# Two modulated attention layers, each followed by product-key expert feed-forward

A Trainium2 kernel in raw Bass, and a series of changes to it. Each change is traced through the code, then its result is given.

SP streams weight chunks into the four slots of `raw`; `split_hi` on ACT and `split_lo` split each chunk except those of `ada` into a high and a low float32r half, and PE sums three products per tile in PSUM. Each layer normalises `x`, projects, attends, projects out, and then picks 16 experts per head from product-key scores in `choose` on DVE. `build` turns the choices into a gate matrix, whose pieces ACT leaves in the arena at `A_WCH` and SP stores to `wdram`; for `experts`, SP reads it back four keys at a time with `gates`. One arena is reused by every phase, and `w_more`, two additional split pairs for the expert chunks, lies over its columns 4096 to 12287. Counting semaphores such as `hi_done`, `lo_done`, `split_used`, `w_evac` and `w_out` order the engines.

## The inputs

The reference program's inputs, by name, type and shape:

~~~text
x: float32 [1, 256, 1024]
c: float32 [1, 1024]
ctx: float32 [1, 256, 1024]
c_ctx: float32 [1024]
l0_ada_w: float32 [1024, 6144]
l0_ada_b: float32 [6144]
l0_norm1: float32 [1024]
l0_norm2: float32 [1024]
l0_w_in: float32 [1024, 2560]
l0_w_out: float32 [1024, 1024]
l0_pool_w: float32 [4, 64, 64]
l0_pool_scale: float32 [256]
l0_diff_qnorm: float32 [64]
l0_diff_knorm: float32 [64]
l0_lambda_q1: float32 [64]
l0_lambda_k1: float32 [64]
l0_lambda_q2: float32 [64]
l0_lambda_k2: float32 [64]
l0_diff_subln: float32 [128]
l0_peer_wq: float32 [1024, 2048]
l0_peer_keys: float32 [8, 2, 128, 128]
l0_peer_u: float32 [16384, 1024]
l0_peer_v: float32 [16384, 1024]
l1_ada_w: float32 [1024, 6144]
l1_ada_b: float32 [6144]
l1_norm1: float32 [1024]
l1_norm2: float32 [1024]
l1_w_in: float32 [1024, 2304]
l1_w_out: float32 [1024, 1024]
l1_gqa_qnorm: float32 [64]
l1_gqa_knorm: float32 [64]
l1_na_qnorm: float32 [64]
l1_na_knorm: float32 [64]
l1_na_rpb: float32 [8, 15, 31]
l1_peer_wq: float32 [1024, 2048]
l1_peer_keys: float32 [8, 2, 128, 128]
l1_peer_u: float32 [16384, 1024]
l1_peer_v: float32 [16384, 1024]
~~~

## The kernel

This version passes the check below. Parts that the changes do not touch are left out, as marked.

~~~python
from contextlib import ExitStack
import numpy as np
import concourse.bass as bass
from concourse import mybir
F32 = mybir.dt.float32
F32R = mybir.dt.float32r
U32 = mybir.dt.uint32
ALU = mybir.AluOpType
ACT = mybir.ActivationFunctionType
AX_X = mybir.AxisListType.X
ds = bass.ds
P = 128
D = 1024
KT = D // P
NCTX, NLAT = 256, 256
NT = NCTX + NLAT
HD = 64
EPS = 1e-6
LAM_INIT = 0.2
HEADS = 8
KEYS = 128
TOPK = 16
NEG = -3.0e38
CW = 256
CHUNK = KT * CW
RAW = 4
ADA_CH = 6 * D // CW
IN_CH = (10, 9)
OUT_CH = D // CW
WQ_CH = HEADS
PEER_CH = 128
GROUPS = PEER_CH // 2
PARTS = [("ada", 0, ADA_CH), ("in", 0, IN_CH[0]), ("out", 0, OUT_CH), ("wq", 0, WQ_CH), ("peer", 0, PEER_CH),
         ("in", 1, IN_CH[1]), ("out", 1, OUT_CH), ("wq", 1, WQ_CH), ("peer", 1, PEER_CH)]
ADA_BODY = ADA_CH // 2
ADA_ROUNDS = 4 * (1 + ADA_CH // HEADS) // RAW
ADA_HEAD = ADA_CH // HEADS
N0, M0, KIND = {}, {}, []
_m = 0
for _what, _l, _k in PARTS:
    N0[_what, _l], M0[_what, _l] = len(KIND), _m
    for _j in range(_k):
        KIND.append((_what, _l, _j))
# ... lines 44 to 46 left out
N_CHUNKS = len(KIND)
N_OF_M = [n for n, k in enumerate(KIND) if k[0] != "ada"]
N_OF_ADA = [[n for n, k in enumerate(KIND) if k[:2] == ("ada", l)] for l in range(2)]
SMALL_SIZES = [("c", KT * 2), ("ada_b", 2 * 48), ("norm", 4 * KT), ("gain", 6), ("subln", 1), ("pscale", 2),
               ("poolw", 2 * HD), ("lam", 4), ("ident", P), ("blockones", P), ("rotT", P), ("iota", P),
               ("ones", P), ("namask", 64), ("eps", 2)]
SMALL, _at = {}, 0
for _n, _w in SMALL_SIZES:
    SMALL[_n] = (_at, _at + _w)
    _at += _w
SMALL_W = _at
ARENA = 18432
A_Q, A_K0, A_V0, A_U, A_YP = 0, 3072, 6144, 9216, 10240
A_K1, A_V1, A_BIAS = 2048, 4608, 7168
A_CS, A_TMP, A_POOLM = 11264, 11776, 15872
A_QJ, A_KEYS, A_REP, A_CAND, A_CREP, A_EQ = 0, 1024, 3072, 3584, 4608, 5632
A_SMALL, A_IDXG, A_IDXT = 7680, 8704, 10240
A_WCH, A_ONEHOT = 0, 11776
A_WG, A_W2, A_ACC, A_GE, A_PT = 0, 4096, 12288, 16384, 17408
A_EQ1 = 16384
A_WIDE, B_NARROW = 3, 4
N_CAND = A_WIDE * TOPK + (TOPK - A_WIDE) * B_NARROW
TL = 32
NA_COLS, GRID_W = 16, 64
TILES = {
    0: [("q", True, 0, False)] * 6 + [("k", True, 1, False)] * 6,
    1: [("q", True, 2, True)] * 4 + [("q", False, 4, True)] * 4 + [("k", True, 3, False)] + [("k", False, 5, False)] * 4,
}
VUNITS = {
    0: [(6, 0, 256, 0, False), (7, 0, 256, 256, False), (8, 0, 256, 512, False), (9, 0, 256, 0, True)],
    1: [(6, 128, 128, 0, False), (7, 0, 256, 128, False), (8, 0, 256, 384, False)],
}
UNITS, DONE = {}, {}
_post = _v = 0
for _l in range(2):
    for _c in range(IN_CH[_l]):
# ... lines 83 to 85 left out
        for _w, _j in _units:
            for _tt in range(1 if _w == "t" else 4):
                if (_w, _j) == _units[-1] and _tt == (0 if _w == "t" else 3):
                    DONE[_l, _w, _j, _tt] = ("split_used", M0["in", _l] + _c + 1)
                elif _w == "t":
                    _post += 1
# ... lines 92 to 95 left out
class Steps:
    def __init__(self, sem):
        self.sem, self.n = sem, 0
    def inc(self):
        self.n += 1
        return self.sem, 1
    def restart(self):
        self.n = 0
def backbone(nc, xT, small, stream, poolm, cs, bias, keys, out):
    with ExitStack() as ctx:
        def sb(name, shape, dt=F32):
            return ctx.enter_context(nc.sbuf_tensor(name, shape, dt))
        sems = {}
        def sem(name):
            if name not in sems:
                sems[name] = ctx.enter_context(nc.semaphore(name))
            return sems[name]
        wdram = nc.dram_tensor("gate_matrix", (P, NT // TL, KEYS, TL), F32, kind="Internal").ap()
        x = sb("x", [P, KT, NT])
        h_hi = sb("h_hi", [P, KT, NT], F32R)
        h_lo = sb("h_lo", [P, KT, NT], F32R)
        raw = sb("raw", [P, RAW, CHUNK])
        w_hi = sb("w_hi", [P, 2, CHUNK], F32R)
        w_lo = sb("w_lo", [P, 2, CHUNK], F32R)
        p_hi = sb("p_hi", [P, 4, NT], F32R)
        p_lo = sb("p_lo", [P, 4, NT], F32R)
        sm = sb("sm", [P, SMALL_W])
        mod = sb("mod", [P, 2, 48, 2])
        gainmod = sb("gainmod", [P, 4, KT, 2])
        silu_c = sb("silu_c", [P, KT, 2])
        lamv = sb("lamv", [P, 8])
        sub8 = sb("sub8", [P, 1])
        ada_row = sb("ada_row", [2, 2, CW])
        stats = sb("stats", [P, 2, 8])
        gate = sb("gate", [P, 1])
        sub_ss = sb("sub_ss", [P, 24])[:]
        sub_dev = sb("sub_dev", [P, 24])[:]
        arena_at = (nc.sbuf_base + 31) // 32 * 32
        arena = sb("arena", [P, ARENA])
        w_more = nc.alloc_sbuf_tensor_at("w_more", [P, 4, CHUNK], F32R, offset=arena_at + 4 * A_W2)
        bank = [ctx.enter_context(nc.psum_tensor(f"bank{i}", [P, 512], F32)) for i in range(8)]
        def view(at, *shape):
            n = int(np.prod(shape))
            v = arena[:, at:at + n]
            if len(shape) == 2:
                v = v.rearrange("p (a b) -> p a b", a=shape[0])
            elif len(shape) == 3:
                v = v.rearrange("p (a b c) -> p a b c", a=shape[0], b=shape[1])
            return v
        def small_of(name, a=0, b=None):
            lo, hi = SMALL[name]
            return sm[:, lo + a:(hi if b is None else lo + b)]
        ident, blockones, rotT, iota, ones = (small_of(n) for n in ("ident", "blockones", "rotT", "iota", "ones"))
        c_in = small_of("c").rearrange("p (a s) -> p a s", s=2)
        rw = [raw[:, s, :].rearrange("p (k n) -> p k n", k=KT) for s in range(RAW)]
        wsplit = [(w_hi[:, s, :], w_lo[:, s, :]) for s in range(2)]
        wsplit += [(w_more[:, 2 * s, :], w_more[:, 2 * s + 1, :]) for s in range(2)]
        wk = [tuple(w.rearrange("p (k n) -> p k n", k=KT) for w in pair) for pair in wsplit]
        tmp = [view(A_TMP + 512 * i, 512) for i in range(8)]
        sq, qg, std = tmp[0:2], tmp[2:4], tmp[4:6]
        t1, t2 = [tmp[6][:, 0:256], tmp[6][:, 256:512]], [tmp[7][:, 0:256], tmp[7][:, 256:512]]
        cos_sin = view(A_CS, 2, NLAT)
        q_of = {0: view(A_Q, 6, NT), 1: view(A_Q, 8, NLAT)}
        k_of = {0: view(A_K0, 6, NT), 1: view(A_K1, 5, NT)}
        v_of = {0: view(A_V0, 4, 768), 1: view(A_V1, 4, 640)}
        u_tok, y_pool, pool_m = view(A_U, 4, 256), view(A_YP, 2, NT), view(A_POOLM, 4, 2, 256)
        na_bias = view(A_BIAS, 16, 256)
        STREAMS = ((0, NCTX, NT), (1, 0, NCTX))
        def streams(c0):
            return [s for s in STREAMS if s[1] >= c0]
        def first_col(l, peer):
            return NCTX if l == 1 else 0
        def slot_of(m):
            for l in range(2):
                if 0 <= m - M0["peer", l] < PEER_CH:
                    return m % 2 + 2 * ((m - M0["peer", l]) // 2 % 2)
            return m % 2
        def chunk_ready(eng, n, i=0):
            eng.wait_ge(sem(f"raw_ready{n % RAW}"), i * 16 + 16 * (n // RAW + 1))
        def split_hi(act, m, i=0, per=0, rounds=None):
            chunk_ready(act, N_OF_M[m], i * (per // RAW if rounds is None else rounds))
            back = 4 if any(2 <= m - M0["peer", l] < PEER_CH for l in range(2)) else 2
            if m >= back:
                act.wait_ge(sem("split_used"), i * per + (m - back + 1))
            act.activation(wsplit[slot_of(m)][0], raw[:, N_OF_M[m] % RAW, :], ACT.Copy).then_inc(sem("hi_done"), 1)
        def split_lo(eng, m, i=0, per=0):
            eng.wait_ge(sem("hi_done"), i * per + (m + 1))
            hi, lo = wsplit[slot_of(m)]
            eng.tensor_tensor(lo, raw[:, N_OF_M[m] % RAW, :], hi, ALU.subtract).then_inc(sem(f"lo_done{m % 2}"), 1)
        def lo_ready(eng, m, i=0, per=0):
            eng.wait_ge(sem(f"lo_done{m % 2}"), i * (per // 2) + (m // 2 + 1))
        def split_ready(pe, m, i=0, per=0):
            lo_ready(pe, m, i, per)
        def mm3(pe, dst, pairs):
            last = None
            for k, ((ah, al), (bh, bl)) in enumerate(pairs):
                pe.matmul(dst, ah, bh, start=(k == 0), stop=False)
                pe.matmul(dst, al, bh, start=False, stop=False)
                last = pe.matmul(dst, ah, bl, start=False, stop=(k == len(pairs) - 1))
            return last
        def feature_tile(pe, dst, slot, col, c0, come=None):
            for k in range(KT):
                if come is not None:
                    pe.wait_ge(sem(come[0]), come[1] + k + 1)
                ah, al = (w[:, k, col:col + P] for w in wk[slot])
                pe.matmul(dst, ah, h_hi[:, k, c0:NT], start=(k == 0), stop=False)
                pe.matmul(dst, al, h_hi[:, k, c0:NT], start=False, stop=False)
                last = pe.matmul(dst, ah, h_lo[:, k, c0:NT], start=False, stop=(k == KT - 1))
            return last
        def norm_t(kt):
            return tmp[3 + kt % 3]
        def mixer_out(l, kt):
            if l == 1:
                return q_of[1][:, kt, :]
            return y_pool[:, kt, :] if kt < 2 else q_of[0][:, kt - 2, :]
        def masks(ntt):
            return [[view(at + 1024 * a, 64, TOPK)[:, 0:ntt * TOPK, :] for a in range(2)] for at in (A_EQ, A_EQ1)]
        def indices(b):
            return view(A_SMALL + 704 + 128 * b, 128).bitcast(U32).rearrange("p (t s k) -> p t s k", t=4, s=2)
        def attention_units(l):
            if l == 0:
                return [(h, c, NT if c >= NCTX else NCTX, h, (P * h,), None)
                        for h in range(6) for c in (NCTX, NCTX + P, 0, P)]
            units = [(j, c, NT, 0, (0, HD), None) for j in range(4) for c in (0, P)]
            return units + [(4 + j, P * b, NT, 1 + j, (P + P * j, P + P * j + HD), (4 * j + b, 4 * j + 2 + b))
                            for j in range(4) for b in range(2)]
        block = ctx.enter_context(nc.Block())
        @block.sync
        def _(sp):
            def raw_free(n, i=0, per=0):
                what, l, j = KIND[n - RAW]
                if what == "ada":
                    sp.wait_ge(sem("ada_used"), i * per + (ADA_CH * l + j + 1))
                else:
                    lo_ready(sp, M0[what, l] + j, i, per)
            def load(n, i=0, per=0):
                if n >= RAW:
                    raw_free(n, i, per)
                src = stream[n] if isinstance(i, int) else stream[ds(i * per + n, 1)].rearrange("a p n -> (a p) n")
                sp.dma_start(raw[:, n % RAW, :], src).then_inc(sem(f"raw_ready{n % RAW}"), 16)
            sp.dma_start(sm[:], small).then_inc(sem("small_in"), 16)
            sp.dma_start(x[:], xT).then_inc(sem("x_in"), 16)
            for n in range(RAW):
                load(n)
            sp.dma_start(view(A_CS, 2 * NLAT), cs).then_inc(sem("cs_in0"), 16)
            sp.dma_start(view(A_POOLM, 2048), poolm).then_inc(sem("poolm_in"), 16)
            with sp.Fori(0, ADA_CH // RAW - 1) as i:
                for k in range(RAW):
                    load(RAW + k, i, RAW)
            wq0 = N0["wq", 0]
            for n in range(ADA_CH, wq0 + 1):
                load(n)
            for h in range(HEADS):
                load(wq0 + (1 + ADA_HEAD) * (h + 1))
                for k in range(ADA_HEAD):
                    load(wq0 + (1 + ADA_HEAD) * h + 1 + k)
            def peer(l):
                n0 = N0["peer", l]
                tokens = NT - first_col(l, True)
                for n in range(n0 if l else n0 + 1, n0 + RAW):
                    load(n)
                with sp.Fori(0, tokens // (2 * TL)) as i:
                    for c in range(2):
                        sp.wait_ge(sem(f"w_evac{l}"), i * 16 + (4 + 8 * c + 8))
                        sp.dma_start(wdram[:, ds(i * 2 + c, 1)].rearrange("p a b c -> p (a b c)"),
                                     view(A_WCH + 4096 * c, 4096)).then_inc(sem(f"w_out{l}_{c}"), 16)
                load(n0 + RAW)
                for c in range(2):
                    sp.wait_ge(sem(f"w_out{l}_{c}"), 16 + 16 * (tokens // (2 * TL)))
                def gates(w, b):
                    ntc = tokens // TL
                    sp.dma_start(view(A_WG + 2048 * b, 16, 4 * TL)[:, 0:ntc, :],
                                 wdram[:, 0:ntc, ds(w * 4, 4), :].rearrange("p a b c -> p a (b c)"))\
                      .then_inc(sem(f"w_in{l}_{b}"), 16)
                gates(0, 0)
                gates(1, 1)
                with sp.Fori(0, GROUPS // 4 - 1) as i:
                    for half in range(2):
                        for k in range(4):
                            load(n0 + RAW + 1 + 4 * half + k, i, 8)
                        sp.wait_ge(sem(f"pm_done{l}"), i * 8 + (2 + 4 * half + 4))
                        gates(i * 2 + (2 + half), half)
                for n in range(n0 + PEER_CH - 3, n0 + PEER_CH):
                    load(n)
            peer(0)
            for n in range(N0["in", 1], N0["peer", 1]):
                load(n)
            peer(1)
            for half in range(2):
                tiles = slice(KT // 2 * half, KT // 2 * (half + 1))
                sp.wait_ge(sem("x_done"), KT + KT // 2 * (half + 1))
                sp.dma_start(out[:, tiles, :], x[:, tiles, NCTX:NT]).then_inc(sem("out_done"), 16)
            sp.wait_ge(sem("out_done"), 32)
        @block.tensor
        def _(pe):
            def ada_chunk(l, c, i, rounds):
                n = N_OF_ADA[l][c]
                row = bank[6 if c % 2 else 4][0:2, 0:CW]
                chunk_ready(pe, n, i * rounds)
                pe.wait_ge(sem(f"row_evac{l}"), i * ADA_BODY + (c + 1))
                for kt in range(KT):
                    last = pe.matmul(row, silu_c[:, kt, :], rw[n % RAW][:, kt, :], start=(kt == 0), stop=(kt == KT - 1))
                last.then_inc(sem("ada_used"), 1)
            def ada_turn(l, c, i):
                if c == 0:
                    pe.wait_ge(sem(f"mod_evac{l}"), i + 1)
                pe.wait_ge(sem(f"row_evac{l}"), i * ADA_BODY + (c + 3))
                for half in range(2):
                    last = pe.matmul(bank[7][:, 4 * c + 2 * half:4 * c + 2 * half + 2],
                                     ada_row[0:2, c % 2, half * P:half * P + P], ident[0:2, 0:2], start=True, stop=True)
                last.then_inc(sem(f"mod_turned{l}"), 1)
            def ada(l):
                pe.wait_ge(sem("silu_done"), 1)
                pe.sem_inc(sem(f"mod_turned{l}"), 2)
                with pe.Fori(0, 2) as i:
                    ada_chunk(l, 0, i, ADA_BODY // RAW)
                    for c in range(1, ADA_BODY):
                        ada_chunk(l, c, i, ADA_BODY // RAW)
                        ada_turn(l, c - 1, i)
                    ada_turn(l, ADA_BODY - 1, i)
            def norm(q):
                c0 = 0 if q < 3 else NCTX
                if q == 2:
                    pe.wait_ge(sem("x_done"), 6)
                for kt in range(KT):
                    pe.wait_ge(sem("nsq"), KT * q + kt + 1)
                    pe.matmul(bank[5][:, c0:NT], ones, sq[kt % 2][:, c0:NT], start=(kt == 0),
                              stop=(kt == KT - 1)).then_inc(sem("nsq_used"), 1)
            def project(l):
# ... lines 325 to 340 left out
                for c in range(IN_CH[l]):
                    m = m0 + c
                    split_ready(pe, m)
                    for what, j in UNITS[l, c]:
# ... lines 345 to 354 left out
                        else:
# ... lines 356 to 358 left out
                            for tt in range(4):
# ... lines 360 to 363 left out
                                last = mm3(pe, bank[6 + tt % 2][:, 0:width],
                                           [((h_hi[:, k, tok], h_lo[:, k, tok]),
                                             (wk[m % 2][0][:, k, col:col + width], wk[m % 2][1][:, k, col:col + width]))
                                            for k in range(KT)])
                                last.then_inc(sem(DONE[l, "v", j, tt][0]), 1)
            def pool():
                pe.wait_ge(sem("v_evac"), 16)
# ... lines 371 to 472 left out
                    def query(j):
                        if j % 2 == 0:
                            split_ready(pe, m0 + j // 2, i, 4)
                        pe.wait_ge(sem(f"qj_done{l}"), i * 8 + (j + 1))
                        last = feature_tile(pe, bank[j % 2][:, 0:tokens], (m0 + j // 2) % 2, P * (j % 2), c0,
                                            ("nlo", KT * (2 * l + 1)) if j == 0 else None)
                        last.then_inc(sem("split_used" if j % 2 else f"qj_in{l}"), 1)
# ... lines 480 to 487 left out
                    def ada_of(h):
                        for c in range(ADA_HEAD * h, ADA_HEAD * h + ADA_HEAD):
                            ada_chunk(1, c, i, ADA_ROUNDS)
                            if c:
                                ada_turn(1, c - 1, i)
# ... lines 493 to 501 left out
            def turn_choices(l):
                ntt = (NT - first_col(l, True)) // P
                idxg = view(A_IDXG, 3, 4, P)
                pe.wait_ge(sem(f"chosen{l}"), HEADS)
                for a in range(3):
                    for tt in range(ntt):
                        last = pe.transpose(bank[4 + a][:, tt * P:tt * P + P], idxg[:, a, tt, :], ident)
                    last.then_inc(sem("choices_turned"), 1)
            def build(l):
                tokens = NT - first_col(l, True)
                oh = view(A_ONEHOT, 4, 8, P)
                with pe.Fori(0, tokens // (2 * TL)) as i:
                    for b in range(16):
                        pe.wait_ge(sem(f"oh_gated{l}"), i * 16 + (b + 1))
                        pe.wait_ge(sem(f"w_evac{l}"), i * 16 + (b + 1))
                        for t in range(4):
                            last = pe.matmul(bank[4 + b % 4][:, t * P:t * P + P], oh[:, b % 4, t, :],
# ... lines 519 to 530 left out
            def experts(l):
                c0 = first_col(l, True)
                T = NT - c0
                m0 = M0["peer", l]
                pe.wait_ge(sem(f"w_evac{l}"), 4 + T // 4)
                def down(m, g, i, mi):
                    split_ready(pe, m, mi, 8)
# ... lines 538 to 557 left out
            pe.wait_ge(sem("lam_prod"), 1)
            pe.matmul(bank[6][:, 0:2], ones[0:HD, :], lamv[0:HD, 0:2], start=True, stop=True).then_inc(sem("lam_dot"), 1)
            norm(0)
            ada(0)
# ... lines 562 to 580 left out
        def _(act):
            eps1, eps64 = small_of("eps", 0, 1), small_of("eps", 1, 2)
            def row(l, c, i):
                act.wait_ge(sem("ada_used"), i * ADA_BODY + (ADA_CH * l + c + 1))
                act.wait_ge(sem(f"mod_turned{l}"), i * ADA_BODY + (c + 1))
                act.activation(ada_row[0:2, c % 2, :], bank[6 if c % 2 else 4][0:2, 0:CW], ACT.Copy)\
                   .then_inc(sem(f"row_evac{l}"), 1)
            def deviation_all(q):
                c0, l, rstd = (0 if q < 3 else NCTX), q // 2, tmp[2]
                if q == 2:
                    act.wait_ge(sem("split_used"), M0["in", 1])
                for kt in range(KT):
                    if kt >= 2:
# ... lines 594 to 602 left out
            def norm(q):
                c0, l, part = (0 if q < 3 else NCTX), q // 2, 3 * (q % 2)
                for kt in range(KT):
                    act.wait_ge(sem("nt"), KT * q + kt + 1)
                    for s, lo, hi in streams(c0):
                        last = act.activation(h_hi[:, kt, lo:hi], norm_t(kt)[:, lo:hi], ACT.Identity,
                                              bias=mod[:, l, part * KT + kt, s:s + 1])
                    last.then_inc(sem("nhi"), 1)
# ... lines 611 to 649 left out
            def pool():
                for pr in range(2):
                    act.wait_ge(sem("pool_mean"), pr + 1)
                    act.activation(y_pool[:, pr, :], bank[6 + pr][:], ACT.Copy).then_inc(sem("pool_evac"), 1)
                for pr in range(2):
                    act.wait_ge(sem("pool_y"), pr + 1)
                    act.activation(y_pool[:, pr, :], bank[4 + pr][:], ACT.Identity,
                                   scale=small_of("pscale", pr, pr + 1)).then_inc(sem("pool_evac"), 1)
            def attention(l):
# ... lines 659 to 677 left out
                def squares(u):
                    j, qc = units[u][:2]
                    act.wait_ge(sem("heads_evac"), u + 1)
                    at = 4 * j + qc // P
                    act.activation(h_hi[:, j, qc:qc + P], q_of[0][:, j, qc:qc + P], ACT.Square,
                                   accum_out=sub_ss[:, at:at + 1]).then_inc(sem("sub_sq"), 1)
                exps(0)
                for u in range(len(units)):
# ... lines 686 to 709 left out
            def project_out(l):
                for c in range(OUT_CH):
                    split_hi(act, M0["out", l] + c + 1)
                act.sem_inc(sem(f"qj_done{l}"), 2)
# ... lines 714 to 718 left out
                def exps(h, i):
                    gd = view(A_SMALL + 576 + 64 * (h % 2), 64)
                    act.wait_ge(sem(f"gd_done{l}"), i * 4 + (h + 1))
                    act.activation(gd[:, 0:tokens // P * TOPK], gd[:, 0:tokens // P * TOPK], ACT.Exp)\
                       .then_inc(sem(f"gexp_done{l}"), 1)
# ... lines 724 to 747 left out
            def turn_choices(l):
# ... lines 749 to 754 left out
                if l == 0:
                    split_hi(act, M0["peer", l] + 1)
            def build(l):
                tokens = NT - first_col(l, True)
                act.sem_inc(sem(f"w_evac{l}"), 4)
                for c in range(2):
                    act.sem_inc(sem(f"w_out{l}_{c}"), 16)
                with act.Fori(0, tokens // (2 * TL)) as i:
                    for b in range(16):
                        c = b // 8
                        if b % 8 == 0:
                            act.wait_ge(sem(f"w_out{l}_{c}"), i * 16 + 16)
                        act.wait_ge(sem(f"w_done{l}"), i * 16 + (b + 1 + 4))
                        piece = view(A_WCH + 4096 * c, KEYS, TL)[:, :, 4 * (b % 8):4 * (b % 8) + 4]
                        act.activation(piece.rearrange("p n t -> p t n"),
                                       bank[4 + b % 4][:].rearrange("p (t n) -> p t n", t=4), ACT.Copy)\
                           .then_inc(sem(f"w_evac{l}"), 1)
            def experts(l):
                T = NT - first_col(l, True)
                m0 = M0["peer", l]
                ge, pt = view(A_GE, 2, NT), view(A_PT, 2, NT)
                def gelu(e, i):
                    if e % 2:
                        act.wait_ge(sem("split_used"), i * 8 + (m0 + max(e - 2, 0) + 1))
                    else:
                        act.wait_ge(sem(f"h_done{l}"), i * 4 + (e // 2 + 1))
                    act.wait_ge(sem(f"pm_done{l}"), i * 8 + (e + 1))
                    act.activation(ge[:, e % 2, 0:T], bank[e % 4][:, 0:T], ACT.Gelu).then_inc(sem(f"ge_done{l}"), 1)
                    act.wait_ge(sem(f"pm_done{l}"), i * 8 + (e + 3))
                    act.wait_ge(sem("split_used"), i * 8 + (m0 - 1 + 2 * (e // 2)))
                    act.activation(p_hi[:, e % 4, 0:T], pt[:, e % 2, 0:T], ACT.Copy).then_inc(sem(f"phi_done{l}"), 1)
                def step(g, i):
                    if not (isinstance(i, int) and g > 1):
                        split_hi(act, m0 + 4 + 2 * g, i, 8)
                    gelu(2 * g + 2, i)
                    if not (isinstance(i, int) and g > 1):
                        split_hi(act, m0 + 5 + 2 * g, i, 8)
                    gelu(2 * g + 3, i)
                gelu(0, 0)
                for c in range(2):
                    act.wait_ge(sem(f"w_out{l}_{c}"), 16 + 16 * (T // (2 * TL)))
                split_hi(act, m0 + 2)
                gelu(1, 0)
                split_hi(act, m0 + 3)
                with act.Fori(0, GROUPS // 4 - 1) as i:
                    for g in range(4):
                        step(g, i)
                for g in range(3):
                    step(g, GROUPS // 4 - 1)
                if l == 0:
                    split_hi(act, M0["in", 1])
            act.wait_ge(sem("small_in"), 16)
            act.activation(silu_c[:], c_in, ACT.Silu).then_inc(sem("silu_done"), 1)
            act.wait_ge(sem("lam_dot"), 1)
            act.activation(lamv[:, 2:4], bank[6][:, 0:2], ACT.Exp).then_inc(sem("lam_exp"), 1)
            act.wait_ge(sem("x_in"), 16)
            deviation_all(0)
            act.sem_inc(sem("row_evac0"), 2)
            with act.Fori(0, 2) as i:
                for c in range(ADA_BODY):
                    row(0, c, i)
            split_hi(act, 0)
            for l in range(2):
                if l:
# ... lines 819 to 833 left out
        def _(dve):
            st = Steps(sem("dve_step"))
            def settle():
                dve.wait_ge(st.sem, st.n)
            def modulation(l, i):
                n = 2 * ADA_BODY
                dve.wait_ge(sem(f"mod_turned{l}"), i * ADA_BODY + (ADA_BODY + 2))
                adab = small_of("ada_b", 48 * l, 48 * l + 48)[:, ds(i * n, n)]
                dve.tensor_tensor(mod[:, l, ds(i * n, n), :], bank[7][:, 0:2 * n].rearrange("p (j s) -> p j s", s=2),
                                  adab.rearrange("p (j s) -> p j s", s=1).broadcast_to([P, n, 2]),
                                  ALU.add).then_inc(sem(f"mod_evac{l}"), 1)
# ... lines 845 to 853 left out
            def inverse_deviation(q):
                c0, rstd = (0 if q < 3 else NCTX), tmp[2]
                dve.wait_ge(sem("nstd"), q + 1)
                dve.reciprocal(rstd[:, c0:NT], rstd[:, c0:NT]).then_inc(*st.inc())
                settle()
            def norm(q):
                c0, l, part, rstd = (0 if q < 3 else NCTX), q // 2, 3 * (q % 2), tmp[2]
                def low(kt):
                    dve.wait_ge(sem("nhi"), KT * q + kt + 1)
                    for s, lo, hi in streams(c0):
                        last = dve.scalar_tensor_tensor(h_lo[:, kt, lo:hi], norm_t(kt)[:, lo:hi],
                                                        mod[:, l, part * KT + kt, s:s + 1], h_hi[:, kt, lo:hi],
                                                        ALU.add, ALU.subtract)
                    last.then_inc(sem("nlo"), 1)
# ... lines 868 to 881 left out
                def finish(j):
                    kind, rope, _, lat = tiles[j]
                    g, b, c0 = 13 * l + j - l, j % 2, NCTX if lat else 0
                    slot = sum(t[0] == kind for t in tiles[:j])
                    dst = (q_of if kind == "q" else k_of)[l][:, slot, :]
                    dlat = dst[:, 0:NLAT] if lat and l == 1 else dst[:, NCTX:NT]
                    dve.wait_ge(sem("post_std"), g + 1)
                    dve.reciprocal(std[b][:, c0:NT], std[b][:, c0:NT]).then_inc(*st.inc())
                    dve.wait_ge(sem("post_rot"), g + 1)
                    if rope:
                        dve.tensor_tensor(t1[b], qg[b][:, NCTX:NT], cos_sin[:, 0, :], ALU.mult).then_inc(*st.inc())
                        dve.tensor_tensor(t2[b], bank[4 + b][:, 0:NLAT], cos_sin[:, 1, :], ALU.mult).then_inc(*st.inc())
                        settle()
                        dve.tensor_tensor(t1[b], t1[b], t2[b], ALU.add).then_inc(*st.inc())
                        if not lat:
                            dve.tensor_tensor(dst[:, 0:NCTX], qg[b][:, 0:NCTX], std[b][:, 0:NCTX], ALU.mult)
                        settle()
                        dve.tensor_tensor(dlat, t1[b], std[b][:, NCTX:NT], ALU.mult).then_inc(sem("post_done"), 1)
                    else:
                        settle()
                        width = NT - c0
                        dve.tensor_tensor(dst[:, 0:width], qg[b][:, c0:NT], std[b][:, c0:NT],
                                          ALU.mult).then_inc(sem("post_done"), 1)
# ... lines 905 to 946 left out
                def heads(u):
                    j, qc = units[u][:2]
                    dve.wait_ge(sem("heads_done"), base + u + 1)
                    dve.tensor_copy(q_of[l][:, j, qc:qc + P], bank[6 + u % 2][:, 0:P]).then_inc(sem("heads_evac"), 1)
# ... lines 951 to 959 left out
            def mixed(l):
# ... lines 961 to 969 left out
                if l == 0:
# ... lines 971 to 973 left out
                    for h in range(6):
                        if h >= 2:
                            dve.wait_ge(sem("sub_turned"), h - 1)
                        for qt in range(4):
                            at = 4 * h + qt
                            last = dve.tensor_scalar(sq[h % 2][:, P * qt:P * qt + P], ident, sub_dev[:, at:at + 1],
                                                     None, ALU.mult)
                        last.then_inc(sem("sub_diag"), 1)
# ... lines 982 to 986 left out
                    low(7)
                    return
                for kt in range(KT):
                    low(kt)
            def residual(src, l, part, dt, c0):
                for s, lo, hi in streams(c0):
                    last = dve.scalar_tensor_tensor(x[:, dt, lo:hi], src(lo, hi),
                                                    mod[:, l, part * KT + dt, s:s + 1], x[:, dt, lo:hi], ALU.mult, ALU.add)
                return last
            def project_out(l):
                c0 = first_col(l, True)
                for c in range(OUT_CH):
                    if c + 1 < OUT_CH:
                        split_lo(dve, M0["out", l] + c + 1)
                    for dt in (2 * c, 2 * c + 1):
                        if dt % 2:
                            dve.wait_ge(sem("split_used"), M0["out", l] + c + 1)
                        else:
                            dve.wait_ge(sem("out_in"), 4 * l + c + 1)
                        residual(lambda lo, hi: bank[2 + dt % 2][:, lo:hi], l, 2, dt, c0).then_inc(sem("out_evac"), 1)
            def choose(l):
                tokens = NT - first_col(l, True)
                ntt = tokens // P
                m0 = M0["wq", l]
                rep, cand, crep = view(A_REP, 4, KEYS), view(A_CAND, 4, N_CAND), view(A_CREP, 4, N_CAND)
                eq = masks(ntt)
                sv = view(A_SMALL, 4, 2, TOPK)
                tv = view(A_SMALL + 256, 4, TOPK)
                tp = view(A_SMALL + 320, 64).bitcast(U32).rearrange("p (t k) -> p t k", t=4)
                pab = [view(A_SMALL + 384 + 64 * a, 64).bitcast(U32) for a in range(2)]
                gsum = view(A_SMALL + 512, 4)
                gd = [view(A_SMALL + 576 + 64 * b, 4, TOPK)[:, 0:ntt, :] for b in range(2)]
                idxg = view(A_IDXG, 3, 4, P)
                ts = Steps(sem(f"tk_step{l}"))
                def top16(src, again, vals, idxs, after_reads=None):
                    for tt in range(ntt):
                        dve.max(vals(tt)[:, 0:8], src(tt)).then_inc(*ts.inc())
                    dve.wait_ge(ts.sem, ts.n)
                    for tt in range(ntt):
                        dve.max_index(idxs(tt)[:, 0:8], vals(tt)[:, 0:8], src(tt)).then_inc(*ts.inc())
                        dve.match_replace(again(tt), vals(tt)[:, 0:8], src(tt), NEG).then_inc(*ts.inc())
                    dve.wait_ge(ts.sem, ts.n)
                    for tt in range(ntt):
                        last = dve.max(vals(tt)[:, 8:16], again(tt)).then_inc(*ts.inc())
                    if after_reads is not None:
                        dve.tensor_copy(gate[:], ones[:, 0:1]).then_inc(after_reads, 1)
                    dve.wait_ge(ts.sem, ts.n)
                    for tt in range(ntt):
                        dve.max_index(idxs(tt)[:, 8:16], vals(tt)[:, 8:16], again(tt)).then_inc(*ts.inc())
                def finish(h, i):
                    g, col = gd[h % 2], ds(i * 64 + TOPK * h, TOPK)
                    dve.wait_ge(sem(f"gexp_done{l}"), i * 4 + (h + 1))
                    dve.tensor_reduce(gsum[:, 0:ntt], g, AX_X, ALU.add).then_inc(*ts.inc())
                    dve.wait_ge(sem(f"picked{l}"), i * 4 + (h + 1))
                    for a in range(2):
                        dve.tensor_reduce(idxg[:, a, 0:ntt, col], eq[h % 2][a].rearrange("p (t k) a -> p t k a", t=ntt),
                                          AX_X, ALU.add)
                    dve.wait_ge(ts.sem, ts.n)
                    dve.reciprocal(gsum[:, 0:ntt], gsum[:, 0:ntt]).then_inc(*ts.inc())
                    dve.wait_ge(ts.sem, ts.n)
                    dve.tensor_tensor(idxg[:, 2, 0:ntt, col], g,
                                      gsum[:, 0:ntt].rearrange("p (t k) -> p t k", k=1)
                                      .broadcast_to([P, ntt, TOPK]), ALU.mult).then_inc(sem(f"chosen{l}"), 1)
                dve.sem_inc(sem(f"sc_free{l}"), 2)
                if l == 0:
                    dve.sem_inc(sem("mod_evac1"), 1)
                with dve.Fori(0, 2) as i:
                    dve.sem_clear(ts.sem)
                    ts.restart()
                    for h in range(4):
                        for p in range(2):
                            j = 2 * h + p
                            dve.wait_ge(sem(f"sc_done{l}"), i * 8 + (j + 1 + 2))
                            dve.tensor_copy(gate[:], ones[:, 0:1])
                            top16(lambda tt: bank[2 + p][:, tt * P:tt * P + P], lambda tt: rep[:, tt, :],
                                  lambda tt: sv[:, tt, p, :], lambda tt: indices(h % 2)[:, tt, p, :], sem(f"sc_free{l}"))
                            dve.wait_ge(ts.sem, ts.n)
                            if h and not p:
                                finish(h - 1, i)
                        for a0, na, nb, at in ((0, A_WIDE, TOPK, 0), (A_WIDE, TOPK - A_WIDE, B_NARROW, A_WIDE * TOPK)):
                            dve.tensor_tensor(cand[:, 0:ntt, at:at + na * nb].rearrange("p t (a b) -> p t a b", b=nb),
                                              sv[:, 0:ntt, 0, a0:a0 + na].rearrange("p t (a b) -> p t a b", b=1)
                                              .broadcast_to([P, ntt, na, nb]),
                                              sv[:, 0:ntt, 1, 0:nb].rearrange("p t (a b) -> p t a b", a=1)
                                              .broadcast_to([P, ntt, na, nb]), ALU.add).then_inc(*ts.inc())
                        dve.wait_ge(ts.sem, ts.n)
                        top16(lambda tt: cand[:, tt, :], lambda tt: crep[:, tt, :], lambda tt: tv[:, tt, :],
                              lambda tt: tp[:, tt, :])
                        dve.wait_ge(ts.sem, ts.n)
                        dve.tensor_tensor(gd[h % 2], tv[:, 0:ntt, :], tv[:, 0:ntt, 0:1].broadcast_to([P, ntt, TOPK]),
                                          ALU.subtract).then_inc(sem(f"gd_done{l}"), 1)
                        tpf = tp[:, 0:ntt, :].rearrange("p t k -> p (t k)")
                        pa, pb = (w[:, 0:ntt * TOPK] for w in pab)
                        dve.tensor_scalar(pa, tpf, 2, None, ALU.logical_shift_right).then_inc(*ts.inc())
                        dve.wait_ge(ts.sem, ts.n)
                        step = TOPK - B_NARROW
                        dve.tensor_scalar(pa, pa, A_WIDE * TOPK // 4, step, ALU.max, ALU.mult).then_inc(*ts.inc())
                        dve.wait_ge(ts.sem, ts.n)
                        dve.scalar_tensor_tensor(tpf, pa, -step * A_WIDE * TOPK // 4, tpf, ALU.add,
                                                 ALU.add).then_inc(*ts.inc())
                        dve.wait_ge(ts.sem, ts.n)
                        dve.tensor_scalar(pa, tpf, 4, None, ALU.logical_shift_right).then_inc(*ts.inc())
                        dve.tensor_scalar(pb, tpf, 15, None, ALU.bitwise_and).then_inc(*ts.inc())
                        dve.wait_ge(ts.sem, ts.n)
                        index = indices(h % 2)[:, 0:ntt]
                        dve.tensor_copy(index.bitcast(F32), index)
# ... lines 1093 to 1101 left out
            def build(l):
# ... lines 1103 to 1105 left out
                with dve.Fori(0, tokens // (2 * TL)) as i:
                    for b in range(16):
                        dve.wait_ge(sem(f"w_done{l}"), i * 16 + (b + 1))
                        at = idxt[:, 0:2, ds(i * (2 * TL) + 4 * b, 4)].rearrange("p s (t n) -> p s t n", n=1)
                        dve.tensor_tensor(oh[:, b % 4].rearrange("p (s t) n -> p s t n", s=2),
                                          iota.rearrange("p (s t n) -> p s t n", s=1, t=1).broadcast_to([P, 2, 4, P]),
                                          at.broadcast_to([P, 2, 4, P]), ALU.is_equal).then_inc(sem(f"onehots{l}"), 1)
                dve.wait_ge(sem(f"w_done{l}"), 4 + tokens // 4)
            def experts(l):
                c0 = first_col(l, True)
                T = NT - c0
# ... lines 1117 to 1127 left out
                def step(g, i):
                    if not (isinstance(i, int) and g > 1):
                        split_lo(dve, m0 + 4 + 2 * g, i, 8)
                    dve.wait_ge(done, i * 32 + (8 * g + 4))
                    add(g, i, range(KT), m0 + 2 + 2 * g)
# ... lines 1133 to 1140 left out
                for dt in range(KT + 1):
                    if dt < KT:
                        add(3, r, [dt], m0 + 2 + 5)
                    if dt:
                        dve.wait_ge(done, 32 * r + 24 + 4 + dt)
                        residual(lambda lo, hi: acc[:, dt - 1, lo - c0:hi - c0], l, 5, dt - 1, c0).then_inc(sem("x_done"), 1)
                if l == 0:
                    split_lo(dve, M0["in", 1])
# ... lines 1149 to 1179 left out
        def _(pool):
            def load_keys(l):
                pool.wait_ge(sem("ylo"), KT * (l + 1))
                pool.dma_start(view(A_KEYS, 2048), keys[l]).then_inc(sem(f"keys_in{l}"), 16)
# ... lines 1184 to 1217 left out
            def experts(l):
                T = NT - first_col(l, True)
# ... lines 1220 to 1253 left out
            experts(0)
            pool.wait_ge(sem("split_used"), M0["in", 1])
            pool.dma_start(view(A_CS, 2 * NLAT), cs).then_inc(sem("cs_in1"), 16)
            pool.dma_start(view(A_BIAS, 4096), bias).then_inc(sem("bias_in"), 16)
# ... lines 1258 to 1291 left out
def chunks_of(w):
    n = w.shape[1] // CW
    return w.reshape(KT, P, n, CW).transpose(2, 1, 0, 3).reshape(n, P, CHUNK)
def pair_heads(w, axis):
    order = np.concatenate([np.arange(h * HD, h * HD + HD) for j in range(4) for h in (j, j + 4)])
    return np.take(w, order, axis)
# ... lines 1298 to 1363 left out
def kernel(**inputs):
# ... lines 1365 to 1368 left out
    args = {k: nc.dram_tensor(k, v.shape, F32, kind="ExternalInput").ap() for k, v in arrays.items()}
    out = nc.dram_tensor("y", (P, KT, NLAT), F32, kind="ExternalOutput").ap()
# ... lines 1371 to 1375 left out
~~~

## The check

Each version is built for the chip and then run in the instruction-level simulator with its race detector on. The run must end, and the outputs must be finite and agree with the reference within bounds. A version can fail by a data race (a PSUM bank conflict among them), a semaphore race, a deadlock, NaN or inf, wrong values, a read of memory that it has not written, or a refusal by the build. The simulator fills memory that was never written with NaN and refuses most reads of bytes that still belong to an earlier tile.

## Change 1, to the kernel above

~~~diff
--- before.py
+++ after.py
@@ -149,7 +149,7 @@
         c_in = small_of("c").rearrange("p (a s) -> p a s", s=2)
         rw = [raw[:, s, :].rearrange("p (k n) -> p k n", k=KT) for s in range(RAW)]
         wsplit = [(w_hi[:, s, :], w_lo[:, s, :]) for s in range(2)]
-        wsplit += [(w_more[:, 2 * s, :], w_more[:, 2 * s + 1, :]) for s in range(2)]
+        wsplit += [(w_more[:, 2 * s, :], w_more[:, 2 * s + 1, :]) for s in (1, 0)]
         wk = [tuple(w.rearrange("p (k n) -> p k n", k=KT) for w in pair) for pair in wsplit]
         tmp = [view(A_TMP + 512 * i, 512) for i in range(8)]
         sq, qg, std = tmp[0:2], tmp[2:4], tmp[4:6]
@@ -167,8 +167,9 @@
             return NCTX if l == 1 else 0
         def slot_of(m):
             for l in range(2):
-                if 0 <= m - M0["peer", l] < PEER_CH:
-                    return m % 2 + 2 * ((m - M0["peer", l]) // 2 % 2)
+                k = m - M0["peer", l]
+                if 0 <= k < PEER_CH and k // 2 % 2:
+                    return 2 + k % 2
             return m % 2
         def chunk_ready(eng, n, i=0):
             eng.wait_ge(sem(f"raw_ready{n % RAW}"), i * 16 + 16 * (n // RAW + 1))
@@ -254,21 +255,31 @@
                 tokens = NT - first_col(l, True)
                 for n in range(n0 if l else n0 + 1, n0 + RAW):
                     load(n)
-                with sp.Fori(0, tokens // (2 * TL)) as i:
-                    for c in range(2):
-                        sp.wait_ge(sem(f"w_evac{l}"), i * 16 + (4 + 8 * c + 8))
-                        sp.dma_start(wdram[:, ds(i * 2 + c, 1)].rearrange("p a b c -> p (a b c)"),
-                                     view(A_WCH + 4096 * c, 4096)).then_inc(sem(f"w_out{l}_{c}"), 16)
-                load(n0 + RAW)
-                for c in range(2):
-                    sp.wait_ge(sem(f"w_out{l}_{c}"), 16 + 16 * (tokens // (2 * TL)))
+                def piece_out(c, i):
+                    sp.wait_ge(sem(f"w_evac{l}"), i * 16 + (4 + 8 * c + 8))
+                    sp.dma_start(wdram[:, ds(i * 2 + c, 1)].rearrange("p a b c -> p (a b c)"),
+                                 view(A_WCH + 4096 * c, 4096)).then_inc(sem(f"w_out{l}_{c}"), 16)
                 def gates(w, b):
                     ntc = tokens // TL
                     sp.dma_start(view(A_WG + 2048 * b, 16, 4 * TL)[:, 0:ntc, :],
                                  wdram[:, 0:ntc, ds(w * 4, 4), :].rearrange("p a b c -> p a (b c)"))\
                       .then_inc(sem(f"w_in{l}_{b}"), 16)
+                rounds = tokens // (2 * TL)
+                with sp.Fori(0, rounds - 1) as i:
+                    for c in range(2):
+                        piece_out(c, i)
+                load(n0 + RAW)
+                piece_out(0, rounds - 1)
+                last, held = wdram[:, 2 * rounds - 1], view(A_WCH + 4096, KEYS, TL)
+                sp.wait_ge(sem(f"w_evac{l}"), 16 * rounds + 4)
+                sp.dma_start(last[:, 0:8], held[:, 0:8, :]).then_inc(sem(f"w_head{l}"), 16)
+                sp.wait_ge(sem(f"w_head{l}"), 16)
+                sp.wait_ge(sem(f"w_out{l}_0"), 16 * rounds + 16)
+                sp.wait_ge(sem(f"w_out{l}_1"), 16 * rounds)
                 gates(0, 0)
+                sp.dma_start(last[:, 8:KEYS], held[:, 8:KEYS, :]).then_inc(sem(f"w_out{l}_1"), 16)
                 gates(1, 1)
+                sp.wait_ge(sem(f"w_out{l}_1"), 16 * rounds + 16)
                 with sp.Fori(0, GROUPS // 4 - 1) as i:
                     for half in range(2):
                         for k in range(4):
~~~

The change exchanges the two w_more slots, rewrites slot_of, and stores the last gate piece in two parts, loading gates(0, 0) and gates(1, 1) before the second part has been waited for. Two things are to be checked: whether every wdram row those two loads read has landed by then, and whether ACT's waits on w_out{l}_1 still keep the splits into w_more behind both reads of held.

`gates(0, 0)` reads key rows 0..3 and `gates(1, 1)` rows 4..7 of all `ntc` blocks, 16 in layer 0 and 8 in layer 1, which is twice `rounds`. Even blocks: ACT's 16 plus `rounds` stores make the awaited 16 * rounds + 16 on `w_out{l}_0`. Odd blocks but the last: 16 plus `rounds - 1` stores make the awaited 16 * rounds on `w_out{l}_1`. Rows 0..7 of the last block are awaited on `w_head{l}`. The second part writes rows 8..127 from columns 4352..8191, while both loads write within columns 0..4095, so every row they read has landed.

ACT waits for `w_out{l}_1` at 144 in layer 0 and 80 in layer 1. Without the second part the count ends at 128 or 64. The Trainium skill's DMA page says the full 16 means all data landed, and no other store on that semaphore is then in flight. SP issues the second part only after `w_head{l}` shows 16, so the first read of `held` is over too. The splits of `m0 + 2` and `m0 + 3` both stand behind that wait, and `split_lo` follows through `hi_done`. Both functions take the slot from `slot_of`, which still gives expert chunks m and m + 4 one slot, as `back` assumes.

Verdict: it passes the check.

Result: the version passed the check.

## Change 2, on top of change 1

~~~diff
--- before.py
+++ after.py
@@ -170,6 +170,7 @@
                 k = m - M0["peer", l]
                 if 0 <= k < PEER_CH and k // 2 % 2:
                     return 2 + k % 2
+            return m % 2 + 2 * ((m - M0["peer", l]) // 2 % 2)
             return m % 2
         def chunk_ready(eng, n, i=0):
             eng.wait_ge(sem(f"raw_ready{n % RAW}"), i * 16 + 16 * (n // RAW + 1))
@@ -802,10 +803,11 @@
                         split_hi(act, m0 + 5 + 2 * g, i, 8)
                     gelu(2 * g + 3, i)
                 gelu(0, 0)
+                split_hi(act, m0 + 2)
+                gelu(1, 0)
+                act.wait_ge(sem(f"w_head{l}"), 16)
                 for c in range(2):
                     act.wait_ge(sem(f"w_out{l}_{c}"), 16 + 16 * (T // (2 * TL)))
-                split_hi(act, m0 + 2)
-                gelu(1, 0)
                 split_hi(act, m0 + 3)
                 with act.Fori(0, GROUPS // 4 - 1) as i:
                     for g in range(4):
~~~

The change adds a return after the loop of slot_of, and in ACT's experts moves split_hi of m0 + 2 and gelu(1, 0) ahead of the w_out waits, adding a wait on w_head. Two things are to be checked: whether the arena columns of that split's slot are free before the w_out waits, and whether slot_of gives each m the slot from which the tensor engine reads wk.

For `m0 + 2`, k is 2, so `slot_of` returns 2 inside its loop. With the pairs built `for s in (1, 0)`, slot 2 is the upper half of `w_more`, arena columns 8192..12287. The stores read columns 0..8191 of `A_WCH`, SP raises `w_head{l}` to 16, and `m0 + 3` stays behind the `w_out` waits. The stores do not conflict with the early split.

The added return stands after the loop, where `l` is 1, and serves every other m. `M0["peer", 1]` is 10 + 4 + 8 + 128 + 9 + 4 + 8 = 171. For m = 1, -170 // 2 = -85 is odd, so the slot is 1 + 2 = 3, and both halves go to `w_more`. PE's `project` reads by parity, as its printed `wk[m % 2]` shows, so chunk 1 is taken from `wk[1]`, whose high half is `w_hi[:, 1, :]`. The first chunk sent there is m = 3 (-84, slot 1), and `split_hi` holds it until `split_used` is 2, after chunk 1 has been used. `lo_done1` counts chunks and not slots, so `split_ready` lets PE through, and it reads a part of `w_hi` that was never written.

Verdict: it reads memory that it has not written, or goes out of bounds.

Result: the version read memory that it had not written, or went out of bounds.

~~~text
RuntimeError: Attempt to read data for sbuf tensor w_hi (id: 10) accessed memory that's uninitialized
~~~

## Change 3, on top of change 1

~~~diff
--- before.py
+++ after.py
@@ -149,7 +149,7 @@
         c_in = small_of("c").rearrange("p (a s) -> p a s", s=2)
         rw = [raw[:, s, :].rearrange("p (k n) -> p k n", k=KT) for s in range(RAW)]
         wsplit = [(w_hi[:, s, :], w_lo[:, s, :]) for s in range(2)]
-        wsplit += [(w_more[:, 2 * s, :], w_more[:, 2 * s + 1, :]) for s in (1, 0)]
+        wsplit += [(w_more[:, 2 * s, :], w_more[:, 2 * s + 1, :]) for s in range(2)]
         wk = [tuple(w.rearrange("p (k n) -> p k n", k=KT) for w in pair) for pair in wsplit]
         tmp = [view(A_TMP + 512 * i, 512) for i in range(8)]
         sq, qg, std = tmp[0:2], tmp[2:4], tmp[4:6]
@@ -167,9 +167,8 @@
             return NCTX if l == 1 else 0
         def slot_of(m):
             for l in range(2):
-                k = m - M0["peer", l]
-                if 0 <= k < PEER_CH and k // 2 % 2:
-                    return 2 + k % 2
+                if 0 <= m - M0["peer", l] < PEER_CH:
+                    return m % 2 + 2 * ((m - M0["peer", l]) // 2 % 2)
             return m % 2
         def chunk_ready(eng, n, i=0):
             eng.wait_ge(sem(f"raw_ready{n % RAW}"), i * 16 + 16 * (n // RAW + 1))
~~~

The change puts the w_more pairs back in ascending order and restores the earlier formula in slot_of, keeping the two-part store of the last gate piece. Two things are to be checked: whether ACT's first split into the w_more pair at A_W2 waits until both parts of held have been read, and whether slot_of returns the same slot for every m that the readers of wk assume.

With ascending order, slot 2 is columns 4096..8191, exactly `held`, and slot 3 is 8192..12287. In layer 0 `m0 + 2` = 24 takes slot 2; in layer 1 `m0` is 171, so 173 takes slot 3 and 174 slot 2. Both splits stand behind ACT's wait on `w_out{l}_1` at 144 or 80. That count is ACT's 16, 16 for each of `rounds - 1` stores, and 16 from the second part, so only the second part completes it. SP issues that part after `w_head{l}` shows 16, so the first part has been read by then. The pair over `held` is free when it is written.

Outside the expert chunks `slot_of` falls through to `return m % 2`, which is what `wk[m % 2]` in `project` and `(m0 + j // 2) % 2` in `query` read. Counted from `m0`, each four expert chunks take slots 0, 1, 2, 3 or 1, 0, 3, 2, and m and m + 4 share one, matching `back = 4`. The rolled loop advances 8 chunks per trip, a multiple of 4, so the slot holds on every trip. `split_hi` and `split_lo` both ask `slot_of`, so the halves stay paired.

Verdict: it passes the check.

Result: the version passed the check.
